# Two-layer recurrent trunk: gated LRU with mLSTM heads, then state-space layer

A Trainium2 kernel in Tile, and a series of changes to it. Each change is traced through the code, then its result is given.

The kernel keeps the residual stream in `acc_t`, sixteen 128-row blocks by 512 positions, and splits activations and most weights into high and low `F32R` parts, so that `mm3` forms each such product with three matmuls. Layer 0 projects the normed input, runs four mLSTM heads and sixteen LRU tiles, and adds their output projections back into `acc`; layer 1 does the same with eight groups of a chunked state-space scan, and a final norm writes `out`. Weights stream through `load_w`, PSUM accumulators come from `mmt` (three banks), `axt` (four banks) and, for `ps_g`, `pon` (one bank), and short-lived tiles rotate over tagged slots. Python generators started by `spawn` and advanced by `tick` set where each later phase stands in the program. The framework derives semaphores from reads and writes in that program order, and when no slot of the tag is free it gives a tile its slot once an earlier tile of the tag is released.

## The inputs

The reference program's inputs, by name, type and shape:

~~~text
x: float32 [1, 512, 2048]
e_norm: float32 [1, 2048]
e_w_in: float32 [1, 2048, 8192]
e_conv_l_w: float32 [1, 4, 2048]
e_conv_l_b: float32 [1, 2048]
e_lru_wa: float32 [1, 16, 128, 128]
e_lru_ba: float32 [1, 2048]
e_lru_wx: float32 [1, 16, 128, 128]
e_lru_bx: float32 [1, 2048]
e_lru_lam: float32 [1, 2048]
e_conv_m_w: float32 [1, 4, 2048]
e_conv_m_b: float32 [1, 2048]
e_w_q: float32 [1, 4, 512, 256]
e_w_k: float32 [1, 4, 512, 256]
e_w_v: float32 [1, 4, 512, 512]
e_w_o: float32 [1, 4, 512, 512]
e_w_if: float32 [1, 4096, 8]
e_b_if: float32 [1, 8]
e_m_norm: float32 [1, 4, 512]
e_w_out: float32 [1, 4096, 2048]
o_norm: float32 [1, 2048]
o_w_in: float32 [1, 2048, 10304]
o_conv_w: float32 [1, 4, 6144]
o_conv_b: float32 [1, 6144]
o_dt_bias: float32 [1, 64]
o_a_log: float32 [1, 64]
o_d_skip: float32 [1, 64]
o_gnorm: float32 [1, 4096]
o_w_out: float32 [1, 4096, 2048]
final_norm: float32 [2048]
~~~

## The kernel

This version passes the check below.

~~~python
from contextlib import ExitStack
import numpy as np
import concourse.bass as bass
import concourse.tile as tile
from concourse import mybir
from concourse._compat import with_exitstack
F32 = mybir.dt.float32
F32R = mybir.dt.float32r
AF = mybir.ActivationFunctionType
ALU = mybir.AluOpType
PSUM = bass.MemoryType.PSUM
DRAM = bass.MemoryType.DRAM
P = 128
S = 512
D = 2048
KD = D // P
EPS = 1e-6
NH = 4
NG = 8
_W = [
    ("e_norm", 16),
    ("ident", 128), ("mask", 128), ("o_norm", 16), ("f_norm", 16),
    ("cl_w", 64), ("cl_b", 16), ("ba", 16), ("bx", 16), ("lam", 16),
    ("cm_w", 64), ("cm_b", 16), ("m_norm", 16), ("b_i", 1), ("b_f", 1),
    ("oc_w", 192), ("oc_b", 48), ("dskip", 32), ("gnorm", 32),
    ("dt_b", 1), ("a_log", 1), ("gsel", 36),
]
OFF = {}
_o = 0
for _n, _c in _W:
    OFF[_n] = (_o, _c)
    _o += _c
NPAR = _o
NRES = OFF["gsel"][0]
LAG = dict(P=6, rs=2, late=3, dtr=15, CB=5, xtr=6, st=4, yo=1, att_rs=4, vtr=2, aitr=12, num=7, pr=2)
VB = (2, 2)
WARM = 7
QS = [(6, 10)] * (NG - 1) + [(4, 6)]
@with_exitstack
def trunk(ctx, tc, x_t, par, w_in0, w_qkvo, w_lru, w_if, w_out0, w_in1, w_out1, out):
    nc = tc.nc
    v, sc, gp, pe = nc.vector, nc.scalar, nc.gpsimd, nc.tensor
    MUL, ADD, SUB, MAX, MIN = ALU.mult, ALU.add, ALU.subtract, ALU.max, ALU.min
    cst = ctx.enter_context(tc.tile_pool(name="cst", bufs=1))
    pmm = ctx.enter_context(tc.tile_pool(name="pmm", bufs=3, space=PSUM))
    pax = ctx.enter_context(tc.tile_pool(name="pax", bufs=4, space=PSUM))
    pon = ctx.enter_context(tc.tile_pool(name="pon", bufs=1, space=PSUM))
    dr = ctx.enter_context(tc.tile_pool(name="dr", bufs=1, space=DRAM))
    def dma(o, i):
        return nc.sync.dma_start(o, i)
    prm = cst.tile([P, NRES], F32, name="prm")
    def pc(name, j=0, n=1):
        o = OFF[name][0] + j
        return prm[:, o:o + n]
    ident = pc("ident", 0, 128)
    mask = pc("mask", 0, 128)
    eps = cst.tile([P, 1], F32, name="eps")
    v.memset(eps, EPS)
    nlam = pc("e_norm", 0, 16)
    aiT = cst.tile([P, 16], F32, name="aiT")
    na = pc("a_log")[0:64]
    dc = pc("b_i", 0, 2)[0:64]
    wp = ctx.enter_context(tc.tile_pool(name="wp", bufs=1))
    cst3 = ctx.enter_context(tc.tile_pool(name="cst3", bufs=1))
    r_bc = cst3.tile([P, S], F32, name="r_bc")
    acc_t = cst3.tile([P, KD, S], F32, name="acc")
    acc = [acc_t[:, k] for k in range(KD)]
    xh = [cst3.tile([P, S], F32R, name=f"xh{k}") for k in range(KD)]
    xl = [cst3.tile([P, S], F32R, name=f"xl{k}") for k in range(KD)]
    xpairs = list(zip(xh, xl))
    cst2 = ctx.enter_context(tc.tile_pool(name="cst2", bufs=1))
    ones_r = cst2.tile([P, P], F32R, name="ones_r")
    ones = ones_r.bitcast(F32)
    raws = [cst2.tile([P, S + 32], F32, name=f"raw{i}")[:, :S + 3] for i in range(2)]
    for t in raws:
        v.memset(t[:, 0:3], 0.0)
    raw_i = [0]
    def next_raw():
        raw_i[0] += 1
        return raws[raw_i[0] % len(raws)]
    gens = []
    def spawn(g):
        gens.append([0, g])
        step(gens[-1])
    def step(e):
        try:
            e[0] = next(e[1])
        except StopIteration:
            gens.remove(e)
    def tick():
        for e in list(gens):
            e[0] -= 1
            if e[0] <= 0:
                step(e)
    def drain():
        while gens:
            tick()
    last_hi, firsts = [], []
    def load_w(src, dsts=(None, None), cuts=(), ahead=3000):
        out = []
        with tc.high_priority(offset=ahead):
            n = src.shape[-1]
            raw = wp.tile([P, 1024], F32, tag="wraw", name="wraw", bufs=2)
            at = (0,) + cuts + (n,)
            for a, b in zip(at, at[1:]):
                nc.sync.dma_start(raw[:, a:b], src[:, a:b])
            for i in range(0, n, 512):
                m = min(512, n - i)
                if dsts[i // 512] is None:
                    hi = wp.tile([P, 512], F32R, tag="whi", name="whi", bufs=4)
                    lo = wp.tile([P, 512], F32R, tag="wlo", name="wlo", bufs=4)
                else:
                    hi, lo = dsts[i // 512]
                at = [i] + [c for c in cuts if i < c < i + m] + [i + m]
                for a, b in zip(at, at[1:]):
                    d = split(hi[:, a - i:b - i], lo[:, a - i:b - i], raw[:, a:b])
                    if i == 0:
                        firsts[:] = last_hi + [d]
                out.append((hi, lo))
        return out
    def mm3(ps, w, mov, first, last):
        (wh, wl), (mh, ml) = w, mov
        pe.matmul(ps, wh, mh, start=first, stop=False)
        pe.matmul(ps, wh, ml, start=False, stop=False)
        pe.matmul(ps, wl, mh, start=False, stop=last)
    def chunk(ps, w, mov, k, n):
        hi, lo = w
        for kk in range(4):
            ks = slice(kk * P, (kk + 1) * P)
            mm3(ps, (hi[:, ks], lo[:, ks]), mov[k + kk], k + kk == 0, k + kk == n - 1)
    def proj(ps, w, mov):
        for c in range(2):
            ws = load_w(w[c])
            for i in range(2):
                chunk(ps, ws[i], mov, 8 * c + 4 * i, KD)
                if (c, i) != (1, 1):
                    tick()
    def split(hi, lo, src):
        last_hi[:] = [sc.copy(hi, src)]
        return v.tensor_tensor(lo, src, hi.bitcast(F32), op=SUB)
    def mmt(name="mm"):
        return pmm.tile([P, S], F32, tag="mm", name=name)
    def axt(name="ax"):
        return pax.tile([P, S], F32, tag="ax", name=name)
    def recip(dst, src, w=S):
        for o in range(0, w, P):
            v.reciprocal(dst[:, o:o + P], src[:, o:o + P])
    def rstd(dst, ssq, n):
        hi, lo = st("rh", F32R), st("rl", F32R)
        split(hi, lo, ssq)
        yield LAG["rs"]
        ps = axt("rs")
        pe.matmul(ps, ones_r, hi, start=True, stop=False)
        pe.matmul(ps, ones_r, lo, start=False, stop=True)
        tmp = st("std")
        sc.activation(tmp, ps, AF.Sqrt, bias=eps, scale=1.0 / n)
        recip(dst, tmp)
    def log1p(dst, e, t1, t2):
        v.tensor_scalar(t1, e, 2.0, None, op0=ADD)
        v.reciprocal(t1, t1)
        v.tensor_tensor(t1, e, t1, op=MUL)
        v.tensor_tensor(t2, t1, t1, op=MUL)
        v.tensor_scalar(dst, t2, 1.0 / 15, 1.0 / 13, op0=MUL, op1=ADD)
        for c in (11, 9, 7, 5, 3, 1):
            v.tensor_tensor(dst, dst, t2, op=MUL)
            v.tensor_scalar(dst, dst, 1.0 / c, None, op0=ADD)
        v.scalar_tensor_tensor(dst, t1, 2.0, dst, op0=MUL, op1=MUL)
    def softplus(dst, x, s, t0, t1, t2):
        v.scalar_tensor_tensor(t0, x, -1.0, x, op0=MUL, op1=MAX)
        sc.activation(t0, t0, AF.Exp, scale=-1.0)
        log1p(dst, t0, t1, t2)
        v.tensor_scalar(t0, x, s, 0.0, op0=MUL, op1=MAX)
        v.tensor_tensor(dst, dst, t0, op=ADD)
    def evac(o, a, b, op):
        with tc.high_priority(offset=1000):
            v.tensor_tensor(o, a, b, op=op)
    def conv(dst, raw, w, b):
        sc.activation(dst, raw[:, 3:3 + S], AF.Identity, bias=b, scale=w[:, 3:4])
        for i in range(3):
            v.scalar_tensor_tensor(dst, raw[:, i:i + S], w[:, i:i + 1], dst, op0=MUL, op1=ADD)
    def prenorm(k, norm):
        last_hi[:] = [sc.mul(xh[k], acc[k], pc(norm, k))]
        v.scalar_tensor_tensor(xl[k], acc[k], pc(norm, k), xh[k].bitcast(F32), op0=MUL, op1=SUB)
    def sumsq(src, first, ssq, sq, eng=gp):
        if first:
            sc.activation(ssq, src, AF.Square)
        else:
            sc.activation(sq, src, AF.Square)
            eng.tensor_tensor(ssq, ssq, sq, op=ADD)
    def outproj(w_out, g, ys, js, done=None):
        for j in js:
            if j % 2 == 0:
                ws = load_w(w_out[j // 2, g])
            ps = mmt("po")
            chunk(ps, ws[j % 2], ys, 0, 4)
            evac(acc[j], acc[j], ps, ADD)
            if done is not None:
                done(j)
            tick()
    qd = [dr.tile([2, P, S], F32, name=f"qd{h}") for h in range(NH)]
    kd = [dr.tile([2, P, S], F32, name=f"kd{h}") for h in range(NH)]
    vd = [dr.tile([P, 4, S], F32, name=f"vd{h}") for h in range(NH)]
    od = [dr.tile([4, P, S], F32, name=f"od{h}") for h in range(NH)]
    md = dr.tile([2 * NH, S], F32, name="md")
    pL0 = tc.tile_pool(name="L0", bufs=1)
    L0 = pL0.__enter__()
    sp = [L0, 6]
    def st(name="s", dt=F32):
        return sp[0].tile([P, S], dt, tag="s", name=name, bufs=sp[1])
    zero = st("zero")[:, :P]
    gp.memset(zero, 0.0)
    warm = axt("warm")
    n0 = OFF["ident"][0]
    sc.dma_start(acc_t[:, 0:1], x_t[:, 0:1])
    dma(prm[:, :n0], par[:, :n0])
    for _ in range(WARM):
        pe.matmul(warm[:, :P], zero, zero, start=True, stop=True)
    sc.activation(aiT[:, 0:1], eps, AF.Square)
    his = []
    def norm_x(lo, hi):
        for k in range(lo, hi):
            prenorm(k, "e_norm")
            his.append(last_hi[0])
    w0 = [load_w(w_in0[16, 0], cuts=(P, 512), ahead=0)]
    dma(acc_t[:, 1:2], x_t[:, 1:2])
    norm_x(0, 2)
    w0.append(load_w(w_in0[17, 0], cuts=(512,), ahead=0))
    for k in range(2, KD, 2):
        last_x = dma(acc_t[:, k:k + 2], x_t[:, k:k + 2])
    norm_x(2, 12)
    with tc.issue_after(last_x.ins):
        for j in range(2):
            w0.append(load_w(w_in0[16 + j, 1], ahead=60))
        dma(prm[:, n0:], par[:, n0:NRES])
    with tc.issue_after(firsts[0].ins), tc.issue_after(firsts[1].ins):
        norm_x(12, KD)
    v.tensor_scalar(ones_r, mask, 0.0, 1.0, op0=MUL, op1=ADD)
    ssq0 = [st("ssq0"), st("ssq0b")]
    for k in range(KD):
        with tc.issue_after(his[min(k + 12, KD - 1)].ins):
            sumsq(acc[k], k < 2, ssq0[k % 2], None if k < 2 else st("sq"), gp if k % 2 else v)
    def yslot(name):
        return (PB.tile([P, S], F32R, tag="yh", name=name + "h", bufs=6),
                PB.tile([P, S], F32R, tag="yl", name=name + "l", bufs=6))
    def xslot(name):
        return (PA.tile([P, S], F32R, tag="yh", name=name + "h", bufs=8),
                PA.tile([P, S], F32R, tag="yl", name=name + "l", bufs=8))
    pA = tc.tile_pool(name="A", bufs=1)
    PA = pA.__enter__()
    wif = PA.tile([P, 32, 8], F32, name="wif")
    dma(wif, w_if)
    ps_g = pon.tile([P, S], F32, tag="on", name="ps_g")
    v.memset(ps_g, 0.0)
    gcount = [0]
    def gate_mm(kt, rhs):
        for i in range(4):
            pe.matmul(ps_g[32 * i:32 * i + 8, :], wif[:, kt[i]], rhs[i],
                      start=(gcount[0] == 0), stop=(gcount[0] == 7), tile_position=(0, 32 * i))
        gcount[0] += 1
    ps01 = [mmt("xm"), mmt("xm")]
    for c in range(2):
        ws = w0[2 * c:2 * c + 2]
        for i in range(2):
            for j in range(2):
                chunk(ps01[j], ws[j][i], xpairs, 8 * c + 4 * i, KD)
    ps01.append(mmt("xm"))
    proj(ps01[2], w_in0[18], xpairs)
    v.tensor_tensor(ssq0[0], ssq0[0], ssq0[1], op=ADD)
    spawn(rstd(r_bc, ssq0[0], D))
    drain()
    ps01.append(axt("xm"))
    proj(ps01[3], w_in0[19], xpairs)
    for h in range(NH):
        xm, xc = [], []
        for t in range(4):
            j = 4 * h + t
            if j > 3:
                ps = mmt("xm")
                proj(ps, w_in0[16 + j], xpairs)
            else:
                ps = ps01[j]
            raw = next_raw()
            evac(raw[:, 3:], ps, r_bc, MUL)
            m = xslot("xm")
            split(m[0], m[1], raw[:, 3:])
            xm.append(m)
            a = st("ca")
            conv(a, raw, pc("cm_w", 4 * j, 4), pc("cm_b", j))
            s = st("cs")
            sc.activation(s, a, AF.Sigmoid)
            v.tensor_tensor(a, a, s, op=MUL)
            c = xslot("xc")
            split(c[0], c[1], a)
            xc.append(c)
            tick()
            if j == 0:
                softplus(nlam, pc("lam", 0, 16), -1.0, *[st("ln")[:, :16] for _ in range(3)])
                v.tensor_scalar(nlam, nlam, -8.0, None, op0=MUL)
        zm = []
        for t in range(4):
            j = 4 * h + t
            ps = mmt("zm")
            proj(ps, w_in0[48 + j], xpairs)
            z = PA.tile([P, S], F32, tag="zm", name="zm", bufs=4)
            evac(z, ps, r_bc, MUL)
            s = st("zs")
            sc.activation(s, z, AF.Sigmoid)
            v.scalar_tensor_tensor(z, z, pc("m_norm", j), s, op0=MUL, op1=MUL)
            zm.append(z)
            tick()
        def vgen(vt, h, t):
            yield LAG["vtr"]
            pt = axt("vtr")
            for s in range(4):
                pe.transpose(pt[:, s * P:(s + 1) * P], vt[:, s * P:(s + 1) * P], ident)
            vn = PA.tile([P, 4, P], F32, tag="vn", name="vn", bufs=2)
            sc.copy(vn.rearrange("p a b -> p (a b)"), pt)
            dma(vd[h][:, :, t * P:(t + 1) * P], vn)
        def ggen(kt, rhs):
            yield 2
            gate_mm(kt, rhs)
        vts = []
        for t in range(4):
            if t % 2 == 0:
                ws = load_w(w_qkvo[h, 2 + t // 2])
            ps = mmt("v")
            chunk(ps, ws[t % 2], xm, 0, 4)
            vt = PA.tile([P, S], F32, tag="vt", name="vt", bufs=5)
            sc.copy(vt, ps)
            vts.append(vt)
            spawn(vgen(vt, h, t))
            tick()
        spawn(ggen([16 + 4 * h + t for t in range(4)], vts))
        for t in range(4):
            if t % 2 == 0:
                ws = load_w(w_qkvo[h, 4 + t // 2])
            ps = mmt("o")
            chunk(ps, ws[t % 2], xm, 0, 4)
            s = st("os")
            sc.activation(s, ps, AF.Sigmoid)
            v.tensor_tensor(zm[t], zm[t], s, op=MUL)
            dma(od[h][t], zm[t])
            tick()
        qk = []
        for t in range(4):
            if t % 2 == 0:
                ws = load_w(w_qkvo[h, 0 + t // 2])
            ps = mmt("qk")
            chunk(ps, ws[t % 2], xc, 0, 4)
            q = PA.tile([P, S], F32, tag="qk", name="qk", bufs=4)
            if t < 2:
                sc.copy(q, ps)
                dma(qd[h][t], q)
            else:
                sc.activation(q, ps, AF.Copy, scale=1.0 / 16)
                dma(kd[h][t - 2], q)
            qk.append(q)
            tick()
        spawn(ggen([2 * h, 2 * h + 1, 8 + 2 * h, 9 + 2 * h], qk))
    ready = []
    def gates():
        gsel = st("gsel")[:, :NPAR - NRES]
        dma(gsel, par[:, NRES:])
        g_s = st("gs")
        sc.copy(g_s, ps_g)
        yield 1
        pg = axt("pg")
        pe.matmul(pg[0:36], gsel, g_s, start=True, stop=True)
        g_i, g_f, g_t0, g_t1, g_t2 = [st(f"g{i}")[0:4] for i in range(5)]
        g_G = st("gG")[0:4]
        v.tensor_scalar(g_i, pg[0:4], pc("b_i")[0:4], None, op0=ADD)
        sc.copy(g_f, pg[32:36])
        v.tensor_scalar(g_f, g_f, pc("b_f")[0:4], None, op0=ADD)
        softplus(g_G, g_f, -1.0, g_t0, g_t1, g_t2)
        for c in range(4):
            cs = slice(c * P, (c + 1) * P)
            v.tensor_tensor_scan(g_t0[:, cs], ones[0:4], g_G[:, cs],
                                 0.0 if c == 0 else g_t0[:, c * P - 1:c * P], op0=MUL, op1=ADD)
        v.tensor_tensor(g_i, g_i, g_t0, op=ADD)
        v.tensor_tensor_scan(g_t1, g_i, g_i, 0.0, op0=MAX, op1=MAX)
        v.tensor_tensor(g_t2, g_t0, g_t1, op=SUB)
        sc.activation(g_t2, g_t2, AF.Exp)
        dma(md[0:NH], g_t1)
        dma(md[NH:2 * NH], g_t2)
        ready.append(True)
        yield LAG["aitr"]
        pt = axt("aitr")
        for s in range(4):
            pe.transpose(pt[:, 4 * s:4 * s + 4], g_i[:, s * P:(s + 1) * P], ident[0:4, 0:4])
        sc.copy(aiT, pt[:, 0:16])
        ready.append(True)
    def lru_tile(j, out_y):
        ps = mmt("xl")
        proj(ps, w_in0[j], xpairs)
        raw = next_raw()
        evac(raw[:, 3:], ps, r_bc, MUL)
        xc = PB.tile([P, S], F32, tag="xc", name="xc", bufs=1)
        conv(xc, raw, pc("cl_w", 4 * j, 4), pc("cl_b", j))
        ch = PB.tile([P, S], F32R, tag="ch", name="ch", bufs=1)
        cl = PB.tile([P, S], F32R, tag="cl", name="cl", bufs=1)
        split(ch, cl, xc)
        tick()
        psz = mmt("zl")
        proj(psz, w_in0[32 + j], xpairs)
        z = PB.tile([P, S], F32, tag="z", name="z", bufs=1)
        evac(z, psz, r_bc, MUL)
        spawn(lru_gates(j, xc, ch, cl, z, out_y))
        tick()
    def lru_gates(j, xc, ch, cl, z, out_y):
        yield LAG["pr"]
        (wh, wl), = load_w(w_lru[j])
        pr, pi = axt("pr"), axt("pi")
        for b, pg in ((0, pr), (1, pi)):
            ws = slice(b * P, (b + 1) * P)
            mm3(pg, (wh[:, ws], wl[:, ws]), (ch, cl), True, True)
        r = st("r")
        i = st("i")
        s = st("zs")
        sc.activation(r, pr, AF.Sigmoid, bias=pc("ba", j))
        sc.activation(i, pi, AF.Sigmoid, bias=pc("bx", j))
        sc.activation(s, z, AF.Sigmoid)
        v.tensor_tensor(z, z, s, op=MUL)
        v.tensor_tensor(i, i, xc, op=MUL)
        v.tensor_scalar(r, r, nlam[:, j:j + 1], None, op0=MUL)
        a = st("a")
        sc.activation(a, r, AF.Exp)
        sc.activation(r, r, AF.Tanh, scale=-1.0)
        a2 = st("a2")
        sc.activation(a2, a, AF.Square)
        v.scalar_tensor_tensor(r, a2, 1.0, r, op0=ADD, op1=MUL)
        sc.activation(r, r, AF.Sqrt)
        v.tensor_tensor(i, i, r, op=MUL)
        v.tensor_tensor_scan(r, a, i, 0.0, op0=MUL, op1=ADD)
        v.tensor_tensor(r, r, z, op=MUL)
        y = yslot("yl")
        split(y[0], y[1], r)
        out_y.append(y)
    def attention(h, yl, out_y):
        def at(name):
            return PB.tile([P, S], F32, tag="at", name=name, bufs=6)
        q = [at("q") for _ in range(2)]
        k = [at("k") for _ in range(2)]
        for t in range(2):
            dma(q[t], qd[h][t])
            dma(k[t], kd[h][t])
        while not ready:
            yield 1
        M, em = at("M"), at("em")
        dma(M, md[h].partition_broadcast(P))
        dma(em, md[NH + h].partition_broadcast(P))
        yield LAG["P"]
        while len(ready) < 2:
            yield 1
        pt = []
        for j in range(4):
            n = S - j * P
            if j < 3:
                p = st("Pt")[:, :n]
            else:
                p = PB.tile([P, n], F32, tag="P3", name="Pt", bufs=1)
            v.tensor_scalar(p, M[:, j * P:], aiT[:, 4 * j + h:4 * j + h + 1], 0.0, op0=SUB, op1=MAX)
            sc.activation(p, p, AF.Exp, scale=-1.0)
            gp.tensor_tensor(p[:, :P], p[:, :P], mask, op=MUL)
            ps = axt("S")
            for t in range(2):
                pe.matmul(ps[:, :n], k[t][:, j * P:(j + 1) * P], q[t][:, j * P:],
                          start=(t == 0), stop=(t == 1))
            v.tensor_tensor(p, p, ps[:, :n], op=MUL)
            if j < 3:
                ph = PB.tile([P, n], F32R, tag=f"Ph{j}", name="Ph", bufs=1)
                pl = PB.tile([P, n], F32R, tag=f"Pl{j}", name="Pl", bufs=1)
                split(ph, pl, p)
                p = (ph, pl)
            pt.append(p)
            if j == 1:
                yield 1
        hs = []
        def load_v(t):
            V = PB.tile([P, 4, P], F32, tag="V", name="V", bufs=VB[0])
            dma(V, vd[h][:, :, t * P:(t + 1) * P])
            vh = PB.tile([P, 3 * P], F32R, tag="vh", name="vh", bufs=VB[1])
            vl = PB.tile([P, 3 * P], F32R, tag="vl", name="vl", bufs=VB[1])
            split(vh, vl, V[:, 0:3].rearrange("p a b -> p (a b)"))
            return V, vh, vl
        vt = load_v(0)
        yield LAG["num"]
        for t in range(4):
            V, vh, vl = vt
            pn = axt("num")
            for j in range(3):
                js = slice(j * P, (j + 1) * P)
                mm3(pn[:, j * P:], (vh[:, js], vl[:, js]), pt[j], j == 0, False)
            pe.matmul(pn[:, 3 * P:], V[:, 3], pt[3], start=False, stop=True)
            if t == 0:
                pd = axt("den")
                for j in range(3):
                    pe.matmul(pd[:, j * P:], ones_r, pt[j][0], start=(j == 0), stop=False)
                    pe.matmul(pd[:, j * P:], ones_r, pt[j][1], start=False, stop=False)
                pe.matmul(pd[:, 3 * P:], ones, pt[3], start=False, stop=True)
                ad = st("ad")
                sc.activation(ad, pd, AF.Abs)
                v.tensor_tensor(em, em, ad, op=MAX)
                recip(em, em)
                ssq = st("ssq")
            if t < 3:
                vt = load_v(t + 1)
            hh = at("h")
            v.tensor_tensor(hh, pn, em, op=MUL)
            hs.append(hh)
            sumsq(hh, t == 0, ssq, None if t == 0 else st("sq"))
            yield 2
        yield LAG["att_rs"]
        yield from rstd(ssq, ssq, S)
        while len(yl) < 4:
            yield 1
        for t in range(4):
            og = PB.tile([P, S], F32, tag="og", name="og", bufs=1)
            dma(og, od[h][t])
            v.tensor_tensor(og, og, ssq, op=MUL)
            v.tensor_tensor(hs[t], hs[t], og, op=MUL)
            y = yslot("ym") if h < NH - 1 else xpairs[t]
            split(y[0], y[1], hs[t])
            out_y.append(y)
    drain()
    pA.__exit__(None, None, None)
    pB = tc.tile_pool(name="B", bufs=1)
    PB = pB.__enter__()
    spawn(gates())
    pend = None
    for g in range(4):
        yl, ym = [], []
        spawn(attention(g, yl, ym))
        for t in range(4):
            lru_tile(4 * g + t, yl)
            if t < 2 and pend is not None:
                assert len(pend[t]) == 4
                outproj(w_out0, 4 * t + g - 1, pend[t], range(KD if t == 0 or g < 3 else 8))
        pend = (yl, ym)
        if g == 2:
            ym2 = ym
    outproj(w_out0, 6, ym2, range(8, KD))
    while len(ym) < 4:
        tick()
    outproj(w_out0, 7, ym, range(KD))
    assert len(yl) == 4
    ssq1 = st("ssq1")
    def last(j):
        prenorm(j, "o_norm")
        sumsq(acc[j], j == 0, ssq1, None if j == 0 else st("sq"))
    outproj(w_out0, 3, yl, range(KD), done=last)
    dad = dr.tile([64, S], F32, name="dad")
    ed = dr.tile([64, S], F32, name="ed")
    dcd = dr.tile([64, 2], F32, name="dcd")
    ps = mmt("dt")
    proj(ps, w_in1[80], xpairs)
    spawn(rstd(r_bc, ssq1, D))
    drain()
    pB.__exit__(None, None, None)
    pL0.__exit__(None, None, None)
    L1 = ctx.enter_context(tc.tile_pool(name="L1", bufs=1))
    sp[0], sp[1] = L1, 5
    def lt(tag, bufs=1, shape=(P, S), dt=F32):
        return L1.tile(list(shape), dt, tag=tag, name=tag, bufs=bufs)
    dasT, dtT, dwT = [lt(n, shape=(P, 4, 64)) for n in ("dasT", "dtT", "dwT")]
    dcb = lt("dcb", shape=(P, 64, 2))
    def dtgen():
        d0, dt, t0, t1, t2 = [lt("xs", 5)[0:64] for _ in range(5)]
        v.tensor_tensor(d0, ps[0:64], r_bc[0:64], op=MUL)
        v.tensor_scalar(d0, d0, pc("dt_b")[0:64], None, op0=ADD)
        softplus(dt, d0, 1.0, t0, t1, t2)
        sc.activation(na, pc("a_log")[0:64], AF.Exp)
        v.tensor_scalar(na, na, -1.0, None, op0=MUL)
        v.tensor_scalar(t0, dt, na, None, op0=MUL)
        for c in range(4):
            cs = slice(c * P, (c + 1) * P)
            v.tensor_tensor_scan(d0[:, cs], ones[0:64], t0[:, cs], 0.0, op0=MUL, op1=ADD)
            sc.activation(t1[:, cs], d0[:, cs], AF.Exp, scale=-1.0, bias=d0[:, (c + 1) * P - 1:(c + 1) * P])
        dma(dad, d0)
        sc.activation(t2, d0, AF.Exp)
        dma(ed, t2)
        v.tensor_copy(dc, t2.rearrange("p (c l) -> p c l", l=P)[:, 1:3, P - 1])
        dma(dcd, dc)
        dma(dcb.rearrange("p a b -> p (a b)"), dcd.rearrange("a b -> (a b)").partition_broadcast(P))
        v.tensor_tensor(t1, t1, dt, op=MUL)
        yield LAG["dtr"]
        for src, dst in ((d0, dasT), (dt, dtT), (t1, dwT)):
            pt = axt("dtr")
            for c in range(4):
                pe.transpose(pt[:, c * 64:(c + 1) * 64], src[:, c * P:(c + 1) * P], ident[0:64, 0:64])
            sc.copy(dst.rearrange("p a b -> p (a b)"), pt[:, 0:256])
        ready.append(True)
    def yslot1(name):
        return lt("yh", 6, dt=F32R), lt("yl", 6, dt=F32R)
    def xbc(j, dst):
        ps = mmt("xbc")
        proj(ps, w_in1[32 + j], xpairs)
        raw = next_raw()
        evac(raw[:, 3:], ps, r_bc, MUL)
        conv(dst, raw, pc("oc_w", 4 * j, 4), pc("oc_b", j))
        s = st("xs")
        sc.activation(s, dst, AF.Sigmoid)
        v.tensor_tensor(dst, dst, s, op=MUL)
    def bcgen(G):
        Bt, Ct = G["Bt"], G["Ct"]
        CB, Bn = lt("CB", shape=(P, 4, P)), lt("Bn", shape=(P, 3 * P))
        G["CB"], G["Bn"] = CB, Bn
        yield LAG["CB"]
        ps = axt("CB")
        for c in range(4):
            cs = slice(c * P, (c + 1) * P)
            pe.matmul(ps[:, cs], Bt[:, cs], Ct[:, cs], start=True, stop=True)
        v.tensor_tensor(CB, ps.rearrange("p (c l) -> p c l", l=P),
                        mask.unsqueeze(1).to_broadcast([P, 4, P]), op=MUL)
        ps = axt("Btr")
        for c in range(3):
            cs = slice(c * P, (c + 1) * P)
            pe.transpose(ps[:, cs], Bt[:, cs], ident)
        sc.copy(Bn, ps[:, :3 * P])
        G["bc"] = True
    def pair(G, t, xs):
        Ct, CB, Bn = G["Ct"], G["CB"], G["Bn"]
        j = 4 * G["g"] + t
        h0 = 2 * j
        pts = []
        dabs = []
        for e in range(2):
            dab = lt("dab", 2)
            dma(dab, dad[h0 + e].partition_broadcast(P))
            dabs.append(dab)
        E = lt("E", 1)
        dma(E[0:64], ed[h0].partition_broadcast(64))
        dma(E[64:128], ed[h0 + 1].partition_broadcast(64))
        yield LAG["xtr"]
        assert G["bc"] and len(ready) == 3
        ps = axt("xtr")
        for c in range(4):
            cs = slice(c * P, (c + 1) * P)
            pe.transpose(ps[:, cs], xs[:, cs], ident)
        p4 = ps.rearrange("p (c h d) -> p c h d", h=2, d=64)
        xdt = lt("xdt", 2, (P, 4, P))
        xw = lt("xw", 2, (P, 3, P))
        v.tensor_tensor(xw.rearrange("p c (h d) -> p c h d", d=64), p4[:, 0:3],
                        dwT[:, 0:3, h0:h0 + 2].unsqueeze(3).to_broadcast([P, 3, 2, 64]), op=MUL)
        v.tensor_tensor(xdt.rearrange("p c (h d) -> p c h d", d=64), p4,
                        dtT[:, :, h0:h0 + 2].unsqueeze(3).to_broadcast([P, 4, 2, 64]), op=MUL)
        for e in range(2):
            pt = lt("Pt", 2, (P, 4, P))
            for c in range(4):
                v.tensor_scalar(pt[:, c], dabs[e][:, c * P:(c + 1) * P], dasT[:, c, h0 + e:h0 + e + 1], 0.0,
                                op0=SUB, op1=MIN)
            sc.activation(pt, pt, AF.Exp)
            v.tensor_tensor(pt, pt, CB, op=MUL)
            pts.append(pt)
        yield LAG["st"]
        pst = axt("st")
        for c in range(3):
            cs = slice(c * P, (c + 1) * P)
            pe.matmul(pst[:, cs], Bn[:, cs], xw[:, c], start=True, stop=True)
        Sx = lt("Sx", 1, (P, 3, P))
        sc.copy(Sx[:, 0], pst[:, 0:P])
        for c in (1, 2):
            v.tensor_tensor(Sx[:, c].rearrange("p (h d) -> p h d", d=64),
                            Sx[:, c - 1].rearrange("p (h d) -> p h d", d=64),
                            dcb[:, h0:h0 + 2, c - 1].unsqueeze(2).to_broadcast([P, 2, 64]), op=MUL)
            v.tensor_tensor(Sx[:, c], Sx[:, c], pst[:, c * P:(c + 1) * P], op=ADD)
        pd = axt("yd")
        for c in range(4):
            for e in range(2):
                pe.matmul(pd[e * 64:(e + 1) * 64, c * P:(c + 1) * P], xdt[:, c, e * 64:(e + 1) * 64],
                          pts[e][:, c], start=True, stop=True)
        v.scalar_tensor_tensor(xs, xs, pc("dskip", j), pd, op0=MUL, op1=ADD)
        yield LAG["yo"]
        po = axt("yo")
        for c in range(1, 4):
            cs = slice(c * P, (c + 1) * P)
            pe.matmul(po[:, cs], Sx[:, c - 1], Ct[:, cs], start=True, stop=True)
        v.tensor_tensor(E[:, P:], E[:, P:], po[:, P:], op=MUL)
        v.tensor_tensor(xs[:, P:], xs[:, P:], E[:, P:], op=ADD)
        G["y"][t] = xs
    def ztile(G, t):
        j = 4 * G["g"] + t
        ps = mmt("z")
        proj(ps, w_in1[j], xpairs)
        z = lt("z", 1)
        evac(z, ps, r_bc, MUL)
        s = st("zs")
        sc.activation(s, z, AF.Sigmoid)
        v.tensor_tensor(z, z, s, op=MUL)
        def fin():
            while G["y"][t] is None:
                yield 1
            y = G["y"][t]
            v.tensor_tensor(y, y, z, op=MUL)
            if t == 0:
                G["ssq"] = lt("ssq")
            sumsq(y, t == 0, G["ssq"], None if t == 0 else st("sq"))
            G["n"] += 1
        spawn(fin())
    def late(G):
        while G["n"] < 4:
            yield 1
        yield LAG["late"] if G["g"] < NG - 1 else 1
        ssq = G["ssq"]
        yield from rstd(ssq, ssq, S)
        for t in range(4):
            y = G["y"][t]
            v.scalar_tensor_tensor(y, y, pc("gnorm", 4 * G["g"] + t), ssq, op0=MUL, op1=MUL)
            if G["g"] == NG - 1 and t >= 2:
                p = xpairs[KD - 4 + t]
            else:
                p = yslot1("y")
            split(p[0], p[1], y)
            G["out"].append(p)
    spawn(dtgen())
    prev = None
    for g in range(NG):
        G = dict(g=g, bc=False, y=[None] * 4, n=0, out=[])
        G["Bt"], G["Ct"] = lt("Bt"), lt("Ct")
        xbc(32 + g, G["Bt"])
        tick()
        xbc(40 + g, G["Ct"])
        spawn(bcgen(G))
        tick()
        def q(lo, hi):
            if prev is not None and hi > lo:
                assert len(prev["out"]) == 4
                outproj(w_out1, prev["g"], prev["out"], range(lo, hi))
        for t in range(4):
            xs = lt("xs", 5)
            xbc(4 * g + t, xs)
            spawn(pair(G, t, xs))
            tick()
            if t == 1:
                q(0, QS[g][0])
        for t in range(4):
            ztile(G, t)
            tick()
            if t == 1:
                q(*QS[g])
        spawn(late(G))
        q(QS[g][1], KD)
        prev = G
    drain()
    wl = []
    for j in range(0, KD, 2):
        wl += load_w(w_out1[j // 2, NG - 1], (xpairs[j], xpairs[j + 1]) if j < KD - 2 else (None, None))
    H = S // 2
    for hf in range(2):
        hs = slice(hf * H, (hf + 1) * H)
        ssq = st("ssq2")[:, :H]
        for j in range(KD):
            pst = mmt("po")
            for kk in range(4):
                ks = slice(kk * P, (kk + 1) * P)
                y = prev["out"][kk]
                mm3(pst[:, :H], (wl[j][0][:, ks], wl[j][1][:, ks]), (y[0][:, hs], y[1][:, hs]), kk == 0, kk == 3)
            a = acc[j][:, hs]
            evac(a, a, pst[:, :H], ADD)
            if j < KD - 1:
                sumsq(a, j == 0, ssq, None if j == 0 else st("sq")[:, :H])
            else:
                sq = st("sq")[:, :H]
                sc.activation(sq, a, AF.Square)
            sc.mul(a, a, pc("f_norm", j))
        r = r_bc[:, hs]
        ps = axt("rs")
        pe.matmul(ps[:, :H], ones, ssq, start=True, stop=False)
        pe.matmul(ps[:, :H], ones, sq, start=False, stop=True)
        std = st("std")[:, :H]
        sc.activation(std, ps[:, :H], AF.Sqrt, bias=eps, scale=1.0 / D)
        recip(r, std, H)
        done = 0
        for j in range(KD):
            a = acc[j][:, hs]
            (gp if j in (1, 4, 7, 10, 13) else v).tensor_tensor(a, a, r, op=MUL)
            if j in (3, 7, 11, 13, 15):
                dma(out[hf, :, done:j + 1], acc_t[:, done:j + 1, hs])
                done = j + 1
def _cm(vec):
    return np.ascontiguousarray(vec.reshape(-1, P).T)
def _wpack(w):
    k, n = w.shape
    return np.ascontiguousarray(
        w.reshape(k // 1024, 8, P, n // P, P).transpose(3, 0, 2, 1, 4)).reshape(n // P, k // 1024, P, 1024)
def _wpair(w):
    k, n = w.shape
    return np.ascontiguousarray(
        w.reshape(k // 512, 4, P, n // 256, 2, P).transpose(3, 0, 2, 4, 1, 5)).reshape(n // 256, k // 512, P, 1024)
def _taps(w):
    t, c = w.shape
    return np.ascontiguousarray(w.reshape(t, c // P, P).transpose(2, 1, 0)).reshape(P, -1)
def _col(vec, at=0):
    o = np.zeros((P, 1), np.float32)
    o[at:at + vec.shape[0], 0] = vec
    return o
def _pack(i):
    i = {k: np.asarray(a) for k, a in i.items()}
    gsel = np.zeros((P, 36), np.float32)
    for b in range(4):
        for c in range(2 * NH):
            gsel[32 * b + c, c if c < NH else 32 + c - NH] = 1.0
    par = {
        "ident": np.eye(P, dtype=np.float32),
        "mask": np.triu(np.ones((P, P), np.float32)),
        "gsel": gsel,
        "e_norm": _cm(i["e_norm"][0]), "o_norm": _cm(i["o_norm"][0]), "f_norm": _cm(i["final_norm"]),
        "cl_w": _taps(i["e_conv_l_w"][0]), "cl_b": _cm(i["e_conv_l_b"][0]),
        "ba": _cm(i["e_lru_ba"][0]), "bx": _cm(i["e_lru_bx"][0]), "lam": _cm(i["e_lru_lam"][0]),
        "cm_w": _taps(i["e_conv_m_w"][0]), "cm_b": _cm(i["e_conv_m_b"][0]),
        "m_norm": _cm(i["e_m_norm"][0].reshape(-1)),
        "b_i": _col(i["e_b_if"][0, :NH]), "b_f": _col(i["e_b_if"][0, NH:]),
        "oc_w": _taps(i["o_conv_w"][0]), "oc_b": _cm(i["o_conv_b"][0]),
        "dskip": _cm(np.repeat(i["o_d_skip"][0], 64)), "gnorm": _cm(i["o_gnorm"][0]),
        "dt_b": _col(i["o_dt_bias"][0]), "a_log": _col(i["o_a_log"][0]),
    }
    par = np.concatenate([par[n] for n, _ in _W], axis=1)
    w_if = i["e_w_if"][0].reshape(32, P, 2 * NH).transpose(1, 0, 2)
    qkvo = np.stack([
        np.concatenate([_wpair(i[n][0, h])[:, 0] for n in ("e_w_q", "e_w_k", "e_w_v", "e_w_o")])
        for h in range(NH)])
    w1 = i["o_w_in"][0]
    w1 = np.concatenate([w1, np.zeros((D, 64), np.float32)], axis=1)
    return {
        "x_t": np.ascontiguousarray(i["x"][0].T.reshape(KD, P, S).transpose(1, 0, 2)),
        "par": np.ascontiguousarray(par),
        "w_in0": _wpack(i["e_w_in"][0]),
        "w_qkvo": np.ascontiguousarray(qkvo),
        "w_lru": np.concatenate([i["e_lru_wa"][0], i["e_lru_wx"][0]], axis=2),
        "w_if": np.ascontiguousarray(w_if),
        "w_out0": _wpair(i["e_w_out"][0]),
        "w_in1": _wpack(w1),
        "w_out1": _wpair(i["o_w_out"][0]),
    }
def kernel(**inputs):
    import concourse.bacc as bacc
    from concourse.bass_utils import run_bass_kernel_spmd
    packed = _pack(inputs)
    nc = bacc.Bacc("TRN2", target_bir_lowering=False, num_devices=1)
    arrays, args = {}, []
    for name, a in packed.items():
        arrays[f"in_{name}_dram"] = a
        args.append(nc.dram_tensor(f"in_{name}_dram", a.shape, F32, kind="ExternalInput").ap())
    args.append(nc.dram_tensor("out_0_dram", (2, P, KD, S // 2), F32, kind="ExternalOutput").ap())
    with tile.TileContext(nc) as tc:
        trunk(tc, *args)
    r = run_bass_kernel_spmd(nc, [arrays], core_ids=[0])
    o = r.results[0]["out_0_dram"]
    return np.ascontiguousarray(o.transpose(0, 3, 2, 1)).reshape(1, S, D)
~~~

## The check

Each version is built for the chip and then run in the instruction-level simulator with its race detector on. The run must end, and the outputs must be finite and agree with the reference within bounds. A version can fail by a data race (a PSUM bank conflict among them), a semaphore race, a deadlock, NaN or inf, wrong values, a read of memory that it has not written, or a refusal by the build. The simulator fills memory that was never written with NaN and refuses most reads of bytes that still belong to an earlier tile. Tile gives a tile its slot at its first write; tiles of one tag take their slots in the order in which the code first writes them, while other ready work may be reordered; a deadlock over slots is found when the kernel is built.

## Change 1, to the kernel above

~~~diff
--- before.py
+++ after.py
@@ -95,15 +95,13 @@
     def drain():
         while gens:
             tick()
-    last_hi, firsts = [], []
-    def load_w(src, dsts=(None, None), cuts=(), ahead=3000):
+    last_hi = []
+    def load_w(src, dsts=(None, None), ahead=3000):
         out = []
         with tc.high_priority(offset=ahead):
             n = src.shape[-1]
             raw = wp.tile([P, 1024], F32, tag="wraw", name="wraw", bufs=2)
-            at = (0,) + cuts + (n,)
-            for a, b in zip(at, at[1:]):
-                nc.sync.dma_start(raw[:, a:b], src[:, a:b])
+            dma(raw[:, :n], src)
             for i in range(0, n, 512):
                 m = min(512, n - i)
                 if dsts[i // 512] is None:
@@ -111,11 +109,7 @@
                     lo = wp.tile([P, 512], F32R, tag="wlo", name="wlo", bufs=4)
                 else:
                     hi, lo = dsts[i // 512]
-                at = [i] + [c for c in cuts if i < c < i + m] + [i + m]
-                for a, b in zip(at, at[1:]):
-                    d = split(hi[:, a - i:b - i], lo[:, a - i:b - i], raw[:, a:b])
-                    if i == 0:
-                        firsts[:] = last_hi + [d]
+                split(hi[:, :m], lo[:, :m], raw[:, i:i + m])
                 out.append((hi, lo))
         return out
     def mm3(ps, w, mov, first, last):
@@ -213,32 +207,60 @@
     n0 = OFF["ident"][0]
     sc.dma_start(acc_t[:, 0:1], x_t[:, 0:1])
     dma(prm[:, :n0], par[:, :n0])
+    raw0 = [wp.tile([P, 1024], F32, tag="wraw", name="wraw", bufs=2) for _ in range(2)]
+    for a, b in ((0, 256), (256, 512)):
+        dma(raw0[0][:, a:b], w_in0[16, 0, :, a:b])
+    dma(acc_t[:, 1:2], x_t[:, 1:2])
+    dma(raw0[0][:, 512:], w_in0[16, 0, :, 512:])
+    dma(acc_t[:, 2:3], x_t[:, 2:3])
+    dma(raw0[1], w_in0[16, 1])
+    dma(acc_t[:, 3:4], x_t[:, 3:4])
+    dma(acc_t[:, 4:6], x_t[:, 4:6])
     for _ in range(WARM):
         pe.matmul(warm[:, :P], zero, zero, start=True, stop=True)
     sc.activation(aiT[:, 0:1], eps, AF.Square)
-    his = []
-    def norm_x(lo, hi):
-        for k in range(lo, hi):
+    ssq0 = [st("ssq0"), st("ssq0b")]
+    def sq_x(k):
+        sumsq(acc[k], k < 2, ssq0[k % 2], None if k < 2 else st("sq"), gp if k % 2 else v)
+    ps01 = [mmt("xm"), mmt("xm"), mmt("xm"), axt("xm")]
+    la = lv = None
+    for k in range(KD):
+        if k % 2 == 0:
+            if k >= 4:
+                raw = wp.tile([P, 1024], F32, tag="wraw", name="wraw", bufs=2)
+                dma(raw, w_in0[16 + k // 4, k // 2 % 2])
+                for i in {4: (6,), 6: (8, 10), 8: (12,), 10: (14,)}.get(k, ()):
+                    dma(acc_t[:, i:i + 2], x_t[:, i:i + 2])
+                if k == 8:
+                    dma(prm[:, n0:], par[:, n0:NRES])
+            else:
+                raw = raw0[k // 2]
+        hi = wp.tile([P, 512], F32R, tag="whi", name="whi", bufs=4)
+        lo = wp.tile([P, 512], F32R, tag="wlo", name="wlo", bufs=4)
+        o = 512 * (k % 2)
+        with ExitStack() as q:
+            if k:
+                q.enter_context(tc.issue_after(la.ins))
+                q.enter_context(tc.issue_after(lv.ins))
             prenorm(k, "e_norm")
-            his.append(last_hi[0])
-    w0 = [load_w(w_in0[16, 0], cuts=(P, 512), ahead=0)]
-    dma(acc_t[:, 1:2], x_t[:, 1:2])
-    norm_x(0, 2)
-    w0.append(load_w(w_in0[17, 0], cuts=(512,), ahead=0))
-    for k in range(2, KD, 2):
-        last_x = dma(acc_t[:, k:k + 2], x_t[:, k:k + 2])
-    norm_x(2, 12)
-    with tc.issue_after(last_x.ins):
-        for j in range(2):
-            w0.append(load_w(w_in0[16 + j, 1], ahead=60))
-        dma(prm[:, n0:], par[:, n0:NRES])
-    with tc.issue_after(firsts[0].ins), tc.issue_after(firsts[1].ins):
-        norm_x(12, KD)
-    v.tensor_scalar(ones_r, mask, 0.0, 1.0, op0=MUL, op1=ADD)
-    ssq0 = [st("ssq0"), st("ssq0b")]
-    for k in range(KD):
-        with tc.issue_after(his[min(k + 12, KD - 1)].ins):
-            sumsq(acc[k], k < 2, ssq0[k % 2], None if k < 2 else st("sq"), gp if k % 2 else v)
+            if k == 0:
+                for i in (0, 256):
+                    lv = split(hi[:, i:i + 256], lo[:, i:i + 256], raw[:, i:i + 256])
+            else:
+                lv = split(hi, lo, raw[:, o:o + 512])
+            la = last_hi[0]
+            if 4 <= k < 12:
+                sq_x(2 * k - 8)
+                sq_x(2 * k - 7)
+        for w, m in ((hi, xh), (hi, xl), (lo, xh)):
+            for t in range(4):
+                pe.matmul(ps01[t], w[:, t * P:(t + 1) * P], m[k], start=(k == 0 and w is hi and m is xh),
+                          stop=(k == KD - 1 and w is lo))
+        if k == 12:
+            v.tensor_scalar(ones_r, mask, 0.0, 1.0, op0=MUL, op1=ADD)
+            v.tensor_tensor(ssq0[0], ssq0[0], ssq0[1], op=ADD)
+            spawn(rstd(r_bc, ssq0[0], D))
+            drain()
     def yslot(name):
         return (PB.tile([P, S], F32R, tag="yh", name=name + "h", bufs=6),
                 PB.tile([P, S], F32R, tag="yl", name=name + "l", bufs=6))
@@ -257,25 +279,12 @@
             pe.matmul(ps_g[32 * i:32 * i + 8, :], wif[:, kt[i]], rhs[i],
                       start=(gcount[0] == 0), stop=(gcount[0] == 7), tile_position=(0, 32 * i))
         gcount[0] += 1
-    ps01 = [mmt("xm"), mmt("xm")]
-    for c in range(2):
-        ws = w0[2 * c:2 * c + 2]
-        for i in range(2):
-            for j in range(2):
-                chunk(ps01[j], ws[j][i], xpairs, 8 * c + 4 * i, KD)
-    ps01.append(mmt("xm"))
-    proj(ps01[2], w_in0[18], xpairs)
-    v.tensor_tensor(ssq0[0], ssq0[0], ssq0[1], op=ADD)
-    spawn(rstd(r_bc, ssq0[0], D))
-    drain()
-    ps01.append(axt("xm"))
-    proj(ps01[3], w_in0[19], xpairs)
     for h in range(NH):
         xm, xc = [], []
         for t in range(4):
             j = 4 * h + t
             if j > 3:
-                ps = mmt("xm")
+                ps = axt("xm") if j == 4 else mmt("xm")
                 proj(ps, w_in0[16 + j], xpairs)
             else:
                 ps = ps01[j]
@@ -786,6 +795,10 @@
     k, n = w.shape
     return np.ascontiguousarray(
         w.reshape(k // 512, 4, P, n // 256, 2, P).transpose(3, 0, 2, 4, 1, 5)).reshape(n // 256, k // 512, P, 1024)
+def _kfirst(w):
+    q = w[16:20].reshape(4, 2, P, 4, 2, P).transpose(1, 3, 2, 4, 0, 5)
+    w[16:20] = q.reshape(4, 2, P, 1024)
+    return w
 def _taps(w):
     t, c = w.shape
     return np.ascontiguousarray(w.reshape(t, c // P, P).transpose(2, 1, 0)).reshape(P, -1)
@@ -823,7 +836,7 @@
     return {
         "x_t": np.ascontiguousarray(i["x"][0].T.reshape(KD, P, S).transpose(1, 0, 2)),
         "par": np.ascontiguousarray(par),
-        "w_in0": _wpack(i["e_w_in"][0]),
+        "w_in0": _kfirst(_wpack(i["e_w_in"][0])),
         "w_qkvo": np.ascontiguousarray(qkvo),
         "w_lru": np.concatenate([i["e_lru_wa"][0], i["e_lru_wx"][0]], axis=2),
         "w_if": np.ascontiguousarray(w_if),
~~~

The opening now computes the first four `w_in0` column blocks row block by row block into four `ps01` accumulators, with weights repacked on the host by `_kfirst` and loads, squares and `rstd` moved into that loop. Two things are to be checked: whether `_kfirst` puts at each `raw` slice the weights that the matmul for `k` and `t` reads, and whether each `acc[k]` is loaded before `prenorm` and `sq_x` read it.

`_wpack` puts row block `8c + kk` of column block `j` at `w_in0[j, c]`, columns `128*kk` onward. `_kfirst` writes `kk` as `2a + b` and reorders blocks 16 to 19 to the axes c, a, p, b, t, m. Since `4c + a` equals `k // 2`, row block `k` lands at `w_in0[16 + k // 4, k // 2 % 2]`, with `t` at column `512*(k % 2) + 128*t`. The loop loads that index, offsets by `o = 512 * (k % 2)` and multiplies `w[:, t * P:(t + 1) * P]`. For `k` 0 to 3, `raw0` holds `w_in0[16, 0]` and `w_in0[16, 1]`. `proj` reads none of blocks 16 to 19 here, and all the other blocks keep the `_wpack` order.

Blocks 0 to 5 are loaded before the loop. The table adds 6 and 7 at `k` 4, 8 to 11 at 6, 12 and 13 at 8, 14 and 15 at 10, each ahead of its `prenorm(k)`. `sq_x` takes `2k - 8` and `2k - 7`: blocks 6 and 7 at `k` 7, 8 to 11 at 8 and 9, 12 and 13 at 10, 14 and 15 at 11. Every load precedes its readers, so each read waits for its data.

Verdict: it passes the check.

Result: the version passed the check.

## Change 2, on top of change 1

~~~diff
--- before.py
+++ after.py
@@ -836,7 +836,7 @@
     return {
         "x_t": np.ascontiguousarray(i["x"][0].T.reshape(KD, P, S).transpose(1, 0, 2)),
         "par": np.ascontiguousarray(par),
-        "w_in0": _kfirst(_wpack(i["e_w_in"][0])),
+        "w_in0": _wpack(i["e_w_in"][0]),
         "w_qkvo": np.ascontiguousarray(qkvo),
         "w_lru": np.concatenate([i["e_lru_wa"][0], i["e_lru_wx"][0]], axis=2),
         "w_if": np.ascontiguousarray(w_if),
~~~

The host packing passes `w_in0` straight from `_wpack`, without the `_kfirst` reordering of blocks 16 to 19. Two things are to be checked: whether each 128-column slice of `hi` and `lo` in the opening loop holds the weights for its `k` and `t` under the packed layout, and whether `proj` on blocks from 20 upward reads the layout it expects.

The loop reads, for `k` and `t`, the slice at column `512*(k % 2) + 128*t` of `w_in0[16 + k // 4, k // 2 % 2]`. `_wpack` stores at `w_in0[j, c]`, columns `128*kk`, row block `8c + kk` of column block `j`. The slice is therefore row block `8*(k // 2 % 2) + 4*(k % 2) + t` of column block `16 + k // 4`. The product with `xh[k]` into `ps01[t]` needs row block `k` of column block `16 + t`. For `k` 0 and `t` 1 the loop gets row block 1 of column block 16 where it needs row block 0 of column block 17. The two agree only where `k` is `5*t`, which is 4 of the 64 slices.

`proj` reads column block `j`, half `c`, in steps of 128 rows, and that is the `_wpack` order, so blocks from 20 upward are right.

Shapes and dtypes match, so everything builds and stays finite. The four `ps01` sums mix wrong weights, and `evac`, `conv` and head 0 carry them through `outproj` into `acc` and `out`, which holds wrong values.

Verdict: it gives wrong values.

Result: the version gave wrong values.

~~~text
output 0 (1, 512, 2048): relative error 6.321e-01 (under 2e-2 is asked for); farthest at (0, 65, 1842): -1.1177338361740112 for 2.17231822013855
~~~

## Change 3, on top of change 1

~~~diff
--- before.py
+++ after.py
@@ -244,11 +244,13 @@
                 q.enter_context(tc.issue_after(lv.ins))
             prenorm(k, "e_norm")
             if k == 0:
-                for i in (0, 256):
-                    lv = split(hi[:, i:i + 256], lo[:, i:i + 256], raw[:, i:i + 256])
+                for i, eng in ((0, v.tensor_copy), (256, sc.copy)):
+                    ws = slice(i, i + 256)
+                    la = eng(hi[:, ws], raw[:, ws])
+                    lv = v.tensor_tensor(lo[:, ws], raw[:, ws], hi[:, ws].bitcast(F32), op=SUB)
             else:
                 lv = split(hi, lo, raw[:, o:o + 512])
-            la = last_hi[0]
+                la = last_hi[0]
             if 4 <= k < 12:
                 sq_x(2 * k - 8)
                 sq_x(2 * k - 7)
@@ -283,8 +285,8 @@
         xm, xc = [], []
         for t in range(4):
             j = 4 * h + t
-            if j > 3:
-                ps = axt("xm") if j == 4 else mmt("xm")
+            if h:
+                ps = mmt("xm")
                 proj(ps, w_in0[16 + j], xpairs)
             else:
                 ps = ps01[j]
@@ -308,7 +310,7 @@
         zm = []
         for t in range(4):
             j = 4 * h + t
-            ps = mmt("zm")
+            ps = mmt("zm") if j else axt("zm")
             proj(ps, w_in0[48 + j], xpairs)
             z = PA.tile([P, S], F32, tag="zm", name="zm", bufs=4)
             evac(z, ps, r_bc, MUL)
~~~

The `k == 0` weight split now writes one half of `hi` on the vector engine and the other on the scalar engine, and the extra `axt` accumulator moves from the fifth `xm` tile to the first `zm` tile. Two things are to be checked: whether `la` and `lv` hold the instructions that `issue_after` needs at `k == 1`, and whether `axt("zm")` and `mmt("xm")` obtain PSUM slots without a circular wait.

At `k == 0` the inner loop runs `v.tensor_copy` on columns 0 to 255, then `sc.copy` on 256 to 511, each followed by a vector subtract. After it `la` is the `sc.copy` and `lv` the second subtract, one instruction on the scalar and one on the vector engine. Those are what the two `issue_after` calls at `k == 1` need. For later `k` the `else` branch sets `lv` from `split` and `la` from `last_hi[0]`. All 512 columns of `hi` and `lo` are written, and each `lo` subtracts the `hi` bits just stored.

`if h` selects the same tiles as `j > 3`, because `j` is `4 * h + t`. The `ax` tag has four slots, and its first four tiles in written order are `warm`, `ps01[3]`, the `rs` tile of `rstd` and `axt("zm")`, so the last one finds a free slot. The three `mm` slots belong to `ps01[0]` to `ps01[2]`, each released by its `evac` in the `xm` loop before `mmt("zm")` is written. Those evacuations need `r_bc`, their own sums and a `raw` buffer whose earlier readers are `split` and `conv`, none of which waits for a `zm` tile, so no wait turns back on itself.

Verdict: it passes the check.

Result: the version passed the check.

## Change 4, on top of change 1

~~~diff
--- before.py
+++ after.py
@@ -223,14 +223,14 @@
     def sq_x(k):
         sumsq(acc[k], k < 2, ssq0[k % 2], None if k < 2 else st("sq"), gp if k % 2 else v)
     ps01 = [mmt("xm"), mmt("xm"), mmt("xm"), axt("xm")]
-    la = lv = None
+    queue, la, lv = [], None, None
     for k in range(KD):
         if k % 2 == 0:
             if k >= 4:
                 raw = wp.tile([P, 1024], F32, tag="wraw", name="wraw", bufs=2)
                 dma(raw, w_in0[16 + k // 4, k // 2 % 2])
-                for i in {4: (6,), 6: (8, 10), 8: (12,), 10: (14,)}.get(k, ()):
-                    dma(acc_t[:, i:i + 2], x_t[:, i:i + 2])
+                if k + 2 < KD:
+                    dma(acc_t[:, k + 2:k + 4], x_t[:, k + 2:k + 4])
                 if k == 8:
                     dma(prm[:, n0:], par[:, n0:NRES])
             else:
@@ -249,18 +249,19 @@
             else:
                 lv = split(hi, lo, raw[:, o:o + 512])
             la = last_hi[0]
-            if 4 <= k < 12:
-                sq_x(2 * k - 8)
-                sq_x(2 * k - 7)
+            if k >= 4:
+                sq_x(k - 4)
         for w, m in ((hi, xh), (hi, xl), (lo, xh)):
             for t in range(4):
                 pe.matmul(ps01[t], w[:, t * P:(t + 1) * P], m[k], start=(k == 0 and w is hi and m is xh),
                           stop=(k == KD - 1 and w is lo))
-        if k == 12:
+        if k == KD - 4:
             v.tensor_scalar(ones_r, mask, 0.0, 1.0, op0=MUL, op1=ADD)
-            v.tensor_tensor(ssq0[0], ssq0[0], ssq0[1], op=ADD)
-            spawn(rstd(r_bc, ssq0[0], D))
-            drain()
+    for k in range(KD - 4, KD):
+        sq_x(k)
+    v.tensor_tensor(ssq0[0], ssq0[0], ssq0[1], op=ADD)
+    spawn(rstd(r_bc, ssq0[0], D))
+    drain()
     def yslot(name):
         return (PB.tile([P, S], F32R, tag="yh", name=name + "h", bufs=6),
                 PB.tile([P, S], F32R, tag="yl", name=name + "l", bufs=6))
~~~

The `x_t` loads inside the loop become one pair per even `k`, `sq_x` trails by four blocks with the last four after the loop, and `rstd` follows them. Two things are to be checked: whether every `acc[k]` is loaded before `prenorm` and `sq_x` read it, and whether `sq_x` adds each of the sixteen blocks exactly once before `ssq0` is summed.

Before the loop the loads cover block 0, then 1, 2, 3 and the pair 4 and 5. Inside, `if k + 2 < KD` loads 6 and 7 at `k` 4, 8 and 9 at 6, 10 and 11 at 8, 12 and 13 at 10, 14 and 15 at 12, and nothing at 14. Each pair is traced two steps ahead of the first `prenorm(k)` that reads it. `sq_x(k - 4)` reads a block that `prenorm` has already used four steps earlier. Every read therefore has its write before it in program order and waits for it.

Inside the loop `sq_x(k - 4)` runs for `k` 4 to 15, which is blocks 0 to 11. The loop after it runs `sq_x` for 12 to 15. Sixteen blocks enter once each, and blocks 0 and 1 initialise `ssq0[0]` and `ssq0[1]` through `first`. The add of the two halves comes after, then `rstd` and `drain()`. `ones_r` is written at `k` 12 from `mask`, whose load stands at `k` 8. `r_bc` is complete before the first `evac` is traced.

Verdict: it passes the check.

Result: the version passed the check.

## Change 5, on top of change 1

~~~diff
--- before.py
+++ after.py
@@ -229,8 +229,8 @@
             if k >= 4:
                 raw = wp.tile([P, 1024], F32, tag="wraw", name="wraw", bufs=2)
                 dma(raw, w_in0[16 + k // 4, k // 2 % 2])
-                for i in {4: (6,), 6: (8, 10), 8: (12,), 10: (14,)}.get(k, ()):
-                    dma(acc_t[:, i:i + 2], x_t[:, i:i + 2])
+                if k + 2 < KD:
+                    dma(acc_t[:, k + 2:k + 4], x_t[:, k + 2:k + 4])
                 if k == 8:
                     dma(prm[:, n0:], par[:, n0:NRES])
             else:
~~~

The table that scheduled the `x_t` loads inside the opening loop is replaced by one load of blocks `k + 2` and `k + 3` at each even `k` from 4. Two things are to be checked: whether `prenorm(k)` finds `acc[k]` already loaded, and whether `sq_x(2 * k - 8)` and `sq_x(2 * k - 7)` come after the loads of the blocks they read.

Blocks 0 to 5 are loaded ahead of the loop. The new line then loads 6 and 7 at `k` 4, 8 and 9 at 6, 10 and 11 at 8, 12 and 13 at 10, and 14 and 15 at 12. `prenorm(k)` reads one block per step, always two or more steps behind in the case of a first pair member, so `prenorm(14)` and `prenorm(15)` follow the load at 12. That place holds.

`sq_x` moves twice as fast: for `k` 4 to 11 it reads `2k - 8` and `2k - 7`. At `k` 9 it reads 10 and 11, loaded at 8, and at `k` 10 it reads 12 and 13, loaded at the top of that same step. At `k` 11 it reads 14 and 15, whose load stands at `k` 12. A read waits only for writes traced before it; here the later load instead waits for the read.

So `sc.activation(sq, src, AF.Square)` in `sq_x(14)` reads a part of `acc_t` that no transfer has filled, and the simulator refuses it. A chip would add stale bytes to `ssq0`.

Verdict: it reads memory that it has not written, or goes out of bounds.

Result: the version read memory that it had not written, or went out of bounds.

~~~text
RuntimeError: Attempt to read data for sbuf tensor acc_80 (id: 10) accessed memory that's uninitialized
~~~

## Change 6, to the kernel above

~~~diff
--- before.py
+++ after.py
@@ -683,9 +683,7 @@
         proj(ps, w_in1[j], xpairs)
         z = lt("z", 1)
         evac(z, ps, r_bc, MUL)
-        s = st("zs")
-        sc.activation(s, z, AF.Sigmoid)
-        v.tensor_tensor(z, z, s, op=MUL)
+        sc.activation(z, z, AF.Silu)
         def fin():
             while G["y"][t] is None:
                 yield 1
@@ -714,7 +712,7 @@
     spawn(dtgen())
     prev = None
     for g in range(NG):
-        G = dict(g=g, bc=False, y=[None] * 4, n=0, out=[])
+        G = dict(g=g, bc=False, y=[None] * 4, yd=[None] * 4, n=0, out=[])
         G["Bt"], G["Ct"] = lt("Bt"), lt("Ct")
         xbc(32 + g, G["Bt"])
         tick()
~~~

In `ztile` the sigmoid and multiply on `z` become one in-place `AF.Silu` activation, and the dictionary `G` gains a `yd` list. Two things are to be checked: whether `AF.Silu` is accepted by the build and simulator and gives `z` times its sigmoid within bounds, and whether the `s` slots of `L1` still rotate safely without the `st("zs")` tile.

`evac(z, ps, r_bc, MUL)` writes `z` on the vector engine, and `sc.activation(z, z, AF.Silu)` then reads and rewrites the same elements in place. The Trainium skill, in its page on ScalarE's activation LUTs, lists `Silu` among the engine's functions beside `Sigmoid`. Silu of `z` is `z` times its sigmoid, the product that the two removed lines formed, evaluated from a table like the sigmoid it replaces. Input and output use one access pattern, and `fin` multiplies `y` by `z` later in program order, so it waits for the activation.

Tag `s` has five slots in `L1`. The removed tile had its writer and reader on adjacent lines, so its slot passes to the next tile of the tag in unchanged order. Of the tiles that remain in the group loop, `rh` and `rl` are held across the `yield LAG["rs"]`, which leaves three slots for the `s` of `xbc`, for `sq` and for `std`. Each of those is consumed by the lines right after its write, so each slot comes back. The new `yd` list is host data and issues no instruction.

Verdict: it passes the check.

Result: the version passed the check.

## Change 7, to the kernel above

~~~diff
--- before.py
+++ after.py
@@ -101,9 +101,7 @@
         with tc.high_priority(offset=ahead):
             n = src.shape[-1]
             raw = wp.tile([P, 1024], F32, tag="wraw", name="wraw", bufs=2)
-            at = (0,) + cuts + (n,)
-            for a, b in zip(at, at[1:]):
-                nc.sync.dma_start(raw[:, a:b], src[:, a:b])
+            dma(raw[:, :n], src)
             for i in range(0, n, 512):
                 m = min(512, n - i)
                 if dsts[i // 512] is None:
~~~

`load_w` now fetches its whole weight block with a single `dma(raw[:, :n], src)` in place of one transfer per cut, while the splits still follow `cuts`. Two things are to be checked: whether the single transfer covers every column of `raw` that the splits read for each width `n`, and whether `firsts` and `last_hi` still name the instructions that the later `issue_after` blocks need.

`n` is `src.shape[-1]`, and `dma(raw[:, :n], src)` writes columns 0 to `n - 1` in one transfer. The splits take `i` in steps of 512 with `m = min(512, n - i)`, so they read up to column `i + m`, which never passes `n`. For `n` 1024 with `cuts=(P, 512)` they read 0 to 127, 128 to 511 and 512 to 1023. For `w_lru[j]` the single pair covers the columns that `lru_gates` multiplies as two 128-wide slices. Each split overlaps that transfer and waits for all of it.

`firsts` is filled by `firsts[:] = last_hi + [d]` when `i == 0`, from the `sc.copy` and the subtract that `split` returns. At `norm_x(12, KD)` it holds those of the last `load_w`, on `w_in0[17, 1]`: one scalar and one vector instruction. `his` takes `last_hi[0]` from `prenorm`. Both come from engine instructions that the diff leaves in place. `last_x` comes from its own `dma` call on the sync queue, the queue that `load_w` still uses, so the `issue_after` blocks keep their anchors.

Verdict: it passes the check.

Result: the version passed the check.

## Change 8, to the kernel above

~~~diff
--- before.py
+++ after.py
@@ -32,8 +32,9 @@
     _o += _c
 NPAR = _o
 NRES = OFF["gsel"][0]
-LAG = dict(P=6, rs=2, late=3, dtr=15, CB=5, xtr=6, st=4, yo=1, att_rs=4, vtr=2, aitr=12, num=7, pr=2)
+LAG = dict(P=6, rs=2, late=3, dtr=15, CB=5, xtr=6, st=4, sts=2, yo0=4, yo=2, att_rs=4, vtr=2, aitr=12, num=7, pr=2)
 VB = (2, 2)
+FULL = 8
 WARM = 7
 QS = [(6, 10)] * (NG - 1) + [(4, 6)]
 @with_exitstack
~~~

`LAG["yo"]` goes from 1 to 2, and `LAG` keys `sts` and `yo0` and a constant `FULL` are added. Two things are to be checked: whether the later last phase of `pair` still lets the single-slot tiles `E`, `Sx` and `Ct` be released without a deadlock, and whether `late` fills `prev["out"]` before the assertion in `q`.

`proj` ticks three times, and one tick follows each tile, so in groups from 1 to 6 `pair` is spawned after ticks 11, 15, 25 and 29. Its phases stand 6, 4 and now 2 ticks apart: `Sx` is written at ticks 21, 25, 35, 39 and last read at 23, 27, 37, 41. Each read precedes the next `Sx`. In groups 0 and 7 the pairs are at least four ticks apart, which also exceeds 2. `Ct` is last read at 41, and the group ends at 56; in group 0 it is last read at 35 of 40. `E` of the next pair is traced earlier than the last read of the present `E` and waits for it. That read needs `po`, `Sx` and `xs` of its own pair, and the `xtr` tile ahead of `po` is drained into `xw` and `xdt` without `E`. No circle forms.

`fin` is spawned after ticks 33, 37, 45 and 49, when `y` is already set, so `n` is 4 when `late` starts after 50. It appends its four outputs at 55, and the next `q` comes at tick 16 of the following group. In group 0 `late` starts after tick 40 and fills `out` at tick 5 of group 1.

Verdict: it passes the check.

Result: the version passed the check.

## Change 9, on top of change 1

~~~diff
--- before.py
+++ after.py
@@ -256,11 +256,13 @@
             for t in range(4):
                 pe.matmul(ps01[t], w[:, t * P:(t + 1) * P], m[k], start=(k == 0 and w is hi and m is xh),
                           stop=(k == KD - 1 and w is lo))
-        if k == 12:
+        if k == KD - 4:
             v.tensor_scalar(ones_r, mask, 0.0, 1.0, op0=MUL, op1=ADD)
-            v.tensor_tensor(ssq0[0], ssq0[0], ssq0[1], op=ADD)
-            spawn(rstd(r_bc, ssq0[0], D))
-            drain()
+    for k in range(KD - 4, KD):
+        sq_x(k)
+    v.tensor_tensor(ssq0[0], ssq0[0], ssq0[1], op=ADD)
+    spawn(rstd(r_bc, ssq0[0], D))
+    drain()
     def yslot(name):
         return (PB.tile([P, S], F32R, tag="yh", name=name + "h", bufs=6),
                 PB.tile([P, S], F32R, tag="yl", name=name + "l", bufs=6))
~~~

The sum of `ssq0` and the `rstd` call move from `k == 12` to after the opening loop, preceded there by `sq_x` calls for the last four blocks. Two things are to be checked: whether each block of `acc` enters `ssq0` exactly once across the loop and the new calls, and whether `r_bc` is written before the first `evac` that reads it.

Inside the loop the lines under `if 4 <= k < 12` stay: they call `sq_x(2 * k - 8)` and `sq_x(2 * k - 7)`. Over `k` 4 to 11 that is blocks 0 to 15, so all sixteen have entered `ssq0` by the end of step 11. After the loop `for k in range(KD - 4, KD)` calls `sq_x` on 12, 13, 14 and 15 once more. For these `first` is false, so each square is added to `ssq0[k % 2]` again. The sum holds 20 block terms, with the last four counted twice.

`v.tensor_tensor(ssq0[0], ssq0[0], ssq0[1], op=ADD)`, `rstd` and `drain()` follow, and the first `evac` with `r_bc` is traced after them. The ordering of `r_bc` holds, and `ones_r` is still written at `k` 12.

`rstd` divides by `D`, that is 2048 elements, while the sum covers 2560. With blocks of similar size the mean square is 1.25 times too large and `r_bc` about 0.89 of its value. Every `w_in0` projection is scaled by it before convolutions and gates, so `out` is finite and wrong.

Verdict: it gives wrong values.

Result: the version gave wrong values.

~~~text
output 0 (1, 512, 2048): relative error 1.235e-01 (under 2e-2 is asked for); farthest at (0, 6, 1304): 0.1333831548690796 for -0.7928956151008606
~~~
